# A change to a kernel

A Trainium2 kernel in raw Bass. Each change is traced through the code before it is run; then its result is given, and at the end why.

## The inputs

From the reference program:

~~~python
D_MODEL = 1024
BATCH = 1
SEQ = 512
DEPTH = 2
HEAD_DIM = 64
N_MEM = 256
MEM_HEADS = 4
CROSS_WIDTH = MEM_HEADS * HEAD_DIM
MIX_WIDTH = 12 * HEAD_DIM
ATTN_WIDTH = MIX_WIDTH + CROSS_WIDTH
EPS = 1e-6
NEG = -1e30
MLA_HEADS = 12
MLA_Q_RANK = 384
MLA_KV_RANK = 256
MLA_NOPE = 64
MLA_ROPE = 32
MLA_V = 64
MLA_QK = MLA_NOPE + MLA_ROPE
ROPE_THETA = 10000.0
Q_BLOCK = 128
MLA_IN = MLA_Q_RANK + MLA_KV_RANK + MLA_ROPE + CROSS_WIDTH
SWA_Q_HEADS = 12
SWA_KV_HEADS = 4
SWA_GROUP = SWA_Q_HEADS // SWA_KV_HEADS
WINDOW = 128
SWA_IN = (SWA_Q_HEADS + 2 * SWA_KV_HEADS) * HEAD_DIM + CROSS_WIDTH
D_FF = 4 * D_MODEL
N_MLA_LAYERS = (DEPTH + 1) // 2
N_SWA_LAYERS = DEPTH // 2
DEPTH_2 = 1
CONV_WIDTH_A = D_MODEL // 2
CONV_K = 3
N_HEADS = 8
N_KV_GROUPS = 2
HEADS_PER_GROUP = N_HEADS // N_KV_GROUPS
ATTN_WIDTH_2 = N_HEADS * HEAD_DIM
KV_WIDTH = N_KV_GROUPS * HEAD_DIM
CMP_BLOCK = 32
CMP_STRIDE = 16
SEL_BLOCK = 64
N_SEL = 16
WINDOW_2 = 512
N_NSA_BRANCH = 3
D_FF_2 = 2816
def setup_inputs(seed=0):
    out = dict(first_inputs(seed))
    for name, value in second_inputs(seed + 1).items():
        if name != "x":
            out[name + "_2"] = value
    return out
def setup_inputs(seed=0):
    import zlib
    import numpy as np
    out = dict(_drawn_inputs(seed))
    spreads = {}
    factors = {'attn_norm_g': 5.722,
     'mem_norm_g': 8.0,
     'mla_q_norm_g': 8.0,
     'mla_kv_norm_g': 8.0,
     'swa_sinks': 21.64,
     'norm1_g_2': 3.039,
     'q_norm_g_2': 31.841,
     'k_norm_g_2': 32.543,
     'cmp_k_pe_2': 23.021,
     'cmp_v_pe_2': 31.632,
     'norm2_g_2': 14.154,
     'ffn_conv_b_2': 20.921}
    for name, (base, spread) in spreads.items():
        noise = np.random.default_rng([zlib.crc32(name.encode()), seed]).standard_normal(out[name].shape)
        drawn = base * np.exp(spread * noise) if base else spread * noise
        out[name] = __import__('jax').numpy.asarray(drawn.astype(out[name].dtype))
    for name, factor in factors.items():
        out[name] = (out[name] * factor).astype(out[name].dtype)
    return out
~~~

## The kernel

This version passes the check below. Parts that the changes do not touch are left out, as marked.

~~~python
from contextlib import ExitStack
import numpy as np
import concourse.bass as bass
from concourse import mybir
F32 = mybir.dt.float32
F32R = mybir.dt.float32r
I32 = mybir.dt.int32
ALU = mybir.AluOpType
ACT = mybir.ActivationFunctionType
AXX = mybir.AxisListType.X
P = 128
S = 512
NT = S // P
D = 1024
# ... lines 15 to 21 stand in the diff
ROPE = 32
QK = HD + ROPE
KQ, KKV = 3, 2
NKV = 4
NH2 = 8
NG = 2
CMP = 32
NCMP = (S - CMP) // (CMP // 2) + 1
CH = 8
NCH = 4
FF2 = 22
# ... lines 33 to 39 stand in the diff
TWO_PI_1 = 6.28125
TWO_PI_2 = round((2 * np.pi - TWO_PI_1) * 2 ** 20) / 2 ** 20
TWO_PI_PARTS = [TWO_PI_1, TWO_PI_2, 2 * np.pi - TWO_PI_1 - TWO_PI_2]
PI_MAX = 3.1415925
SCALE = HD ** -0.5
MLA_SCALE = QK ** -0.5
# ... lines 46 to 54 left out
GAIN, NGAIN = columns([
# ... lines 56 to 58 left out
class Plan:
    def __init__(self):
        self.steps, self.tile0, self.out0 = {}, {}, {}
        self.tiles = self.outs = 0
# ... lines 63 to 128 left out
def over(fn, i, n=NCH):
    if isinstance(i, int):
        return fn(i)
    step = fn(1) - fn(0)
    assert all(fn(j) == fn(0) + j * step for j in range(n - 1))
    return i * step + fn(0) if step else fn(0)
class Order:
    def __init__(self, eng, sem):
        self.eng, self.sem, self.n, self.more = eng, sem, 0, 0
    def step(self, ins):
        ins.then_inc(self.sem, 1)
        self.n += 1
    def wait(self):
        self.eng.wait_ge(self.sem, self.more + self.n)
    def then(self, ins):
# ... lines 144 to 158 stand in the diff
    with ctx:
        def tensor(stack, name, shape, dt=F32):
            return stack.enter_context(nc.sbuf_tensor(name, shape, dt))
        X = tensor(ctx, "X", [P, KD, S])
        XH = tensor(ctx, "XH", [P, KD, S], F32R)
        XL = tensor(ctx, "XL", [P, KD, S], F32R)
        RAW = tensor(ctx, "RAW", [P, RING, TW])
        WH = tensor(ctx, "WH", [P, RING, TW], F32R)
        WL = tensor(ctx, "WL", [P, RING, TW], F32R)
        CT = tensor(ctx, "CT", [P, NCONST])
        GV = tensor(ctx, "GV", [P, NGAIN])
        ACC = tensor(ctx, "ACC", [P, S])
# ... lines 171 to 181 stand in the diff
            VM = tensor(block1, "VM", [P, 2, 2, MH * HD])
            PROB1 = tensor(block1, "PROB1", [P, 3, S])
            PT1 = tensor(block1, "PT1", [P, 2, S])
            QX = tensor(block1, "QX", [HD, MH, S])
            with ExitStack() as mla:
                V0 = tensor(mla, "V0", [P, NT, NH * HD])
                COS0 = tensor(mla, "COS0", [P, S])
                SIN0 = tensor(mla, "SIN0", [P, S])
# ... lines 190 to 206 left out
                DT = tensor(mlp, "DT", [P, 2, S])
            with ExitStack() as swa:
                Q1 = tensor(swa, "Q1", [HD, NH, S])
# ... lines 210 to 215 stand in the diff
            YAH = tensor(block2, "YAH", [P, 4, S], F32R)
            YAL = tensor(block2, "YAL", [P, 4, S], F32R)
            with ExitStack() as before:
# ... lines 219 to 228 left out
                with ExitStack() as q_k_v:
                    QN = tensor(q_k_v, "QN", [HD, NH2, S])
                    KN = tensor(q_k_v, "KN", [HD, 2, NG, S])
                    VN = tensor(q_k_v, "VN", [P, NT, 2 * P])
# ... lines 233 to 235 left out
                    GATE = tensor(q_k_v, "GATE", [P, NT, 24])
                    PROB2 = tensor(q_k_v, "PROB2", [P, 2, S])
                    PT2 = tensor(q_k_v, "PT2", [P, 2, S])
# ... lines 239 to 249 left out
        def signal(name):
            if name not in signals:
                signals[name] = ctx.enter_context(nc.semaphore(name))
            return signals[name]
# ... lines 254 to 256 left out
        drained = signal("drained")
# ... lines 258 to 262 left out
        def const(name, a=0, n=1):
            return CT[:, CONST[name] + a:CONST[name] + a + n]
        def gain(name, j=0):
            return GV[:, GAIN[name] + j:GAIN[name] + j + 1]
        IDENT, ONES, TRI = const("ident", 0, P), const("ones", 0, P), const("tri", 0, S)
# ... lines 268 to 274 stand in the diff
        def mix_tile(h, hi=None, lo=None):
            hi, lo = (XH, XL) if hi is None else (hi, lo)
            rows = slice(HD * (h % 2), HD * (h % 2) + HD)
# ... lines 278 to 284 stand in the diff
            units = []
            for h in range(NH):
                g = h // (NH // NKV)
# ... lines 288 to 298 stand in the diff
            for h in range(NH2):
                g = h // (NH2 // NG)
                for b in range(NT):
# ... lines 302 to 322 stand in the diff
            for u in units:
                u.head = h
                h += u.head_end is not None
        IN2 = []
        for o in [0, 1, 2, 3, 4, 5, 6, 7, 11, 15] + list(range(16, 28)):
            IN2.append(("out", o))
            after_out = {4: ("norm", 0), 5: ("rotate", 0), 6: ("norm", 1), 7: ("rotate", 1), 11: ("norm", 2),
                         15: ("rotate", 2), 16: ("norm", 3), 17: ("rotate", 3), 18: ("norm", 4),
# ... lines 331 to 336 left out
        def _(sp):
# ... lines 338 to 350 left out
            for m in range(KD):
                sp.wait_ge(drained, plan.out0["ffn_down"] + m + 1)
# ... lines 353 to 366 left out
        def _(pe):
# ... lines 368 to 371 left out
            def dense(steps_of, i, act, n_tok=S, token_major=(), ready=None, after=None, seen=None):
                seen = set() if seen is None else seen
                tiles_seen = set()
                first = steps_of(0 if not isinstance(i, int) else i)
                o0 = first[0][4]
                for j, (t, c, w, k, o, mark, start, stop) in enumerate(first):
# ... lines 378 to 386 left out
                    bank = BANK[o % RING]
# ... lines 388 to 400 left out
            def sums(norm, tokens=S):
                def step():
                    pe.wait_ge(added, SQUARES0[norm] + NORM_K[norm])
                    for t in range(tokens // P):
                        ins = pe.matmul(BANK[4][:, t:t + 1], ACC[:, blk(t)], ONES[:, 0:1], start=True, stop=True)
                    ins.then_inc(sums_done, 1)
                return step
            def scales(norm, tokens=S):
                def step():
                    n = NORM_NO[norm]
                    if n:
                        pe.wait_ge(scale_used, n)
                    pe.wait_ge(diag_done, n + 1)
                    pe.matmul(BANK[5][:, 0:tokens], ONES, ACC[:, 0:tokens], start=True, stop=True
                              ).then_inc(scale_done, 1)
                return step
            def attention(name, *ready):
                units, prob, pt = ATTENTION[name]
                for sem, value in ready:
                    pe.wait_ge(sem, value)
                n, ns, nt = len(units), len(SCORES), len(TURNED)
                for i in range(n + VALUE_LAG):
                    if i < n:
# ... lines 424 to 430 stand in the diff
                        u = units[j]
# ... lines 432 to 441 stand in the diff
                        u = units[j]
                        pe.wait_ge(signal(name + "_pt"), j + 1)
                        if u.head >= 2 and u.start and (j == 0 or units[j - 1].head != u.head):
                            pe.wait_ge(signal(name + "_lo"), u.head - 1)
                        for kb in range(u.nb):
                            w = min(P, u.nk - kb * P)
                            ins = pe.matmul(BANK[HEAD_OUT[u.head % 2]][0:HD, u.out_cols], u.values[kb],
                                            pt[j % len(pt)][0:w, blk(kb)],
                                            start=u.start and kb == 0, stop=u.stop and kb == u.nb - 1)
                        ins.then_inc(signal(name + "_values"), 1)
# ... lines 452 to 473 left out
            def rotate_key():
                pe.wait_ge(drained, plan.out0["in0"] + 6)
# ... lines 476 to 481 left out
            def rotate_query(h):
                def step():
                    pe.wait_ge(signal("q0_copied"), h + 1)
                    if h >= 2:
                        pe.wait_ge(signal("q0_rotated_read"), h - 1)
                    else:
                        pe.wait_ge(signal("key_placed"), 1)
                    pe.matmul(BANK[6 + h % 2][0:QK, :], const("rot96", 0, QK)[0:QK, :], TMP[0:QK, h % 2, :],
                              start=True, stop=True).then_inc(signal("q0_rotated"), 1)
                return step
            dense(lambda _: plan.steps["up0"], 0,
# ... lines 493 to 495 left out
                  after={14 + h + 1: [rotate_query(h)] for h in range(NH - 1)})
            rotate_query(NH - 1)()
            attention("mla", (drained, plan.out0["wo0"]), (signal("q0_done"), NH))
            dense(lambda _: plan.steps["wo0"], 0, operand(XH, XL), ready=heads_ready("mla"))
            mlp("mlp0")
# ... lines 501 to 507 stand in the diff
            scales("final")()
            def head_sums(j):
# ... lines 510 to 512 left out
                pe.matmul(BANK[6][:], const("head_ones", 0, P), ACC[:], start=True, stop=True
# ... lines 514 to 545 left out
            for what, j in IN2:
                if what == "out":
                    last = j
                else:
                    step = {"norm": head_sums, "rotate": head_rotate, "compress": compress}[what]
# ... lines 551 to 554 left out
            attention("nsa", (drained, plan.out0["merge"]), (signal("kc_done"), 1), (signal("gate_done"), NT),
# ... lines 556 to 575 left out
        def _(act):
            act.dma_start(CT[:], consts).then_inc(consts_in, 16)
            act.dma_start(GV[:], gains).then_inc(consts_in, 16)
# ... lines 579 to 582 left out
            def hi_part(tile_of, i, n_iter=NCH):
# ... lines 584 to 587 left out
                act.activation(WH[:, slot, :], RAW[:, slot, :], ACT.Copy).then_inc(hi_done, 1)
# ... lines 589 to 598 left out
            def square(norm, m, src, tokens=S):
                g = SQUARES0[norm] + m
                if g:
                    act.wait_ge(added, g)
                act.activation(SQ[:, 0:tokens], src, ACT.Square).then_inc(squared, 1)
            def std(norm, tokens=S):
                act.wait_ge(signal("var_done"), NORM_NO[norm] + 1)
                act.activation(STD[:, 0:tokens // P], VAR[:, 0:tokens // P], ACT.Sqrt).then_inc(std_done, 1)
# ... lines 607 to 623 stand in the diff
                        act.wait_ge(signal(name + "_turned"), j + 1)
                        if j >= len(pt):
                            act.wait_ge(signal(name + "_values"), j - len(pt) + 1)
                        w, cols = min(P, u.nk), u.nb * P
                        act.activation(pt[j % len(pt)][0:w, 0:cols], BANK[TURNED[j % len(TURNED)]][0:w, 0:cols],
                                       ACT.Copy).then_inc(signal(name + "_pt"), 1)
                    j = i - VALUE_LAG - 1
                    if j >= 0 and units[j].head_end:
                        u = units[j]
                        act.wait_ge(signal(name + "_values"), j + 1)
                        act.activation(u.head_end[0], BANK[HEAD_OUT[u.head % 2]][0:HD, :], ACT.Copy
                                       ).then_inc(signal(name + "_hi"), 1)
# ... lines 636 to 698 left out
            for m in range(KD):
                act.wait_ge(signal("mem_scaled"), m + 1)
                act.activation(MH_[:, m, :], TMP[:, m % 2, 0:NMEM], ACT.Copy).then_inc(signal("mem_hi"), 1)
# ... lines 702 to 706 left out
            def c_hi(first, n):
                for j in range(first, first + n):
                    act.wait_ge(signal("c_scaled"), j + 1)
                    act.activation(XH[:, j, :], TMP[:, j % 2, :], ACT.Copy).then_inc(signal("c_hi"), 1)
# ... lines 711 to 727 left out
            act.wait_ge(signal("c_lo"), KKV + KQ)
# ... lines 729 to 737 left out
            attention("mla")
            output_projection("wo0", "mlp0", "mlp0")
            mlp("mlp0", "in1", "attn1", "in1")
            act.dma_start(POSB1[:], pos_rows[0]).then_inc(signal("pos1_in"), 16)
            in1 = plan.out0["in1"]
            keep_ahead(in1)
# ... lines 744 to 749 stand in the diff
            act.dma_start(POSB2[:], pos_rows[1]).then_inc(signal("pos2_in"), 16)
            act.dma_start(W1[:], cmp_w1).then_inc(signal("w_cmp_in"), 16)
            act.dma_start(W2[:], cmp_w2).then_inc(signal("w_cmp_in"), 16)
# ... lines 753 to 764 left out
            def head_square(j):
# ... lines 766 to 770 left out
                act.activation(ACC[:], R32[:, j, :], ACT.Square).then_inc(signal("head_squares"), 1)
            last = 0
            for what, j in IN2:
                if what == "out":
# ... lines 775 to 782 left out
                    if j >= 18 and (j - 16) % 3 == 2:
                        m = (j - 16) // 3
                        act.wait_ge(signal("ya_done"), m + 1)
                        act.activation(YAH[:, m, :], PT2[:, m % 2, :], ACT.Copy).then_inc(signal("ya_hi"), 1)
                elif what == "norm":
                    act.wait_ge(signal("head_var"), j + 1)
                    act.activation(SQ[:], SQ[:], ACT.Sqrt).then_inc(signal("head_std"), 1)
                    if j < 5:
                        head_square(j + 1)
                elif what == "compress" and j == 1:
                    act.wait_ge(signal("cmp_bias"), 1)
                    for x_ in range(2):
                        act.activation(H1[:, x_, 0:2 * NCMP], BANK[4][0:HD, 64 * x_:64 * x_ + 2 * NCMP], ACT.Silu,
                                       bias=CB[0:HD, x_:x_ + 1]).then_inc(signal("cmp_silu"), 1)
                elif what == "compress" and j == 3:
                    act.wait_ge(signal("cmp_var"), 1)
                    act.activation(KC[:, 0:2 * NCMP], KC[:, 0:2 * NCMP], ACT.Sqrt).then_inc(signal("cmp_std"), 1)
            attention("nsa")
            mo = plan.out0["merge"]
            for m in range(KD):
                for g in range(2):
                    keep_ahead(mo + 4 * m + g)
                    act.wait_ge(drained, mo + 4 * m + g + 1)
                    act.activation(TMP[:, g, :], TMP[:, g, :], ACT.Sigmoid).then_inc(signal("merge_gate"), 1)
                keep_ahead(mo + 4 * m + 3)
                act.wait_ge(signal("mix_done"), m + 1)
                act.activation(MIXH[:, m, :], TMP[:, 0, :], ACT.Copy).then_inc(signal("mix_hi"), 1)
            output_projection("wo2", "norm2", "norm2")
            fo = plan.out0["ffn_up"]
            def ffn_body(i, keep, first=False):
                for j in range(2):
# ... lines 814 to 819 left out
                    act.activation(TMP[:, 1, :], TMP[:, 0, :], ACT.Silu, bias=b).then_inc(signal("silu_done"), 1)
                    keep(2 * j + 1)
                    act.wait_ge(signal("h2_done"), over(lambda c: 2 * c + j + 1, i, FF2 // 2 + 1))
                    dst = H2H[:, 2 * i + j, :] if isinstance(i, int) else \
                        H2H[:, bass.ds(i * 2 + j, 1), :].rearrange("p a n -> p (a n)")
                    act.activation(dst, SQ[:], ACT.Copy).then_inc(signal("h2_hi"), 1)
# ... lines 826 to 832 left out
        def _(dve):
            own = Order(dve, signal("dve_own"))
            def add_square(norm, m, tokens=S):
                g = SQUARES0[norm] + m
                dve.wait_ge(squared, g + 1)
                if m == 0:
                    ins = dve.tensor_copy(ACC[:, 0:tokens], SQ[:, 0:tokens])
                else:
# ... lines 841 to 847 stand in the diff
                                  ).then_inc(signal("var_done"), 1)
# ... lines 849 to 855 stand in the diff
            def scale_rows(norm, dst, tokens=S):
                n = NORM_NO[norm]
                dve.wait_ge(scale_done, n + 1)
                dve.tensor_copy(dst[:, 0:tokens], BANK[5][:, 0:tokens]).then_inc(scale_used, 1)
                dve.wait_ge(scale_used, n + 1)
            def x_lo(stage, norm_gain, m):
                dve.wait_ge(signal(stage + "_x_hi"), m + 1)
                dve.scalar_tensor_tensor(XL[:, m, :], X[:, m, :], gain(norm_gain, m), XH[:, m, :].bitcast(F32),
                                         ALU.mult, ALU.subtract).then_inc(signal(stage + "_x_lo"), 1)
# ... lines 865 to 878 stand in the diff
            def angles(pos, posf, inv, angle, turns, cos, sin, done):
                c1 = TWO_PI_PARTS
                own.then(dve.tensor_copy(posf, pos))
                own.then(dve.tensor_scalar(angle, posf, inv, None, ALU.mult))
                for dst, quarter in ((cos, 0.25), (sin, 0.0)):
                    own.then(dve.tensor_scalar(turns, angle, 1.0 / (2 * np.pi), quarter, ALU.mult, ALU.add))
                    own.then(dve.tensor_scalar(turns, turns, MAGIC, -MAGIC, ALU.add, ALU.add))
                    own.then(dve.scalar_tensor_tensor(dst, turns, -c1[0], angle, ALU.mult, ALU.add))
                    own.then(dve.scalar_tensor_tensor(dst, turns, -c1[1], dst, ALU.mult, ALU.add))
                    own.then(dve.scalar_tensor_tensor(dst, turns, -c1[2], dst, ALU.mult, ALU.add))
                    own.then(dve.tensor_scalar(dst, dst, 2 * np.pi * quarter, PI_MAX, ALU.add, ALU.min))
                    dve.tensor_scalar(dst, dst, -PI_MAX, None, ALU.max).then_inc(signal(done), 1)
            def attention(name):
                units, prob, pt = ATTENTION[name]
                n = len(units)
# ... lines 894 to 931 stand in the diff
                        hi, lo = u.head_end
                        dve.wait_ge(signal(name + "_hi"), u.head + 1)
                        dve.tensor_tensor(lo, BANK[HEAD_OUT[u.head % 2]][0:HD, :], hi.bitcast(F32), ALU.subtract
                                          ).then_inc(signal(name + "_lo"), 1)
            def output_projection(stage, norm, x_stage):
                o0 = plan.out0[stage]
                for m in range(KD + 1):
                    if m < KD:
                        bank = output(o0 + m)
                        dve.tensor_tensor(X[:, m, :], X[:, m, :], bank[:], ALU.add).then_inc(drained, 1)
# ... lines 942 to 997 left out
            def c_out(j):
                dve.tensor_tensor(C32[:, j, :], output(in0 + j)[:], RBC[:], ALU.mult).then_inc(drained, 1)
# ... lines 1000 to 1003 left out
            for m in range(KD + 1):
# ... lines 1005 to 1009 left out
                if m >= 1:
                    dve.wait_ge(signal("mem_hi"), m)
                    dve.wait_ge(signal("mem_scaled"), m)
                    dve.tensor_tensor(ML_[:, m - 1, :], TMP[:, (m - 1) % 2, 0:NMEM], MH_[:, m - 1, :].bitcast(F32),
# ... lines 1014 to 1016 left out
            c_out(3)
            c_out(4)
# ... lines 1019 to 1026 stand in the diff
                    if j < first + n:
                        if j >= 2:
                            dve.wait_ge(signal("c_lo"), j - 1)
                        dve.scalar_tensor_tensor(TMP[:, j % 2, :], C32[:, j, :], gain(norm, j - first), ACC[:],
                                                 ALU.mult, ALU.mult).then_inc(signal("c_scaled"), 1)
                    if j > first:
# ... lines 1033 to 1036 left out
            def mem_out(o):
                l, q = o // 4, o % 4
                if q < 2:
                    both_halves(memo + o, KM[:, l, :, :], q)
                else:
                    dve.tensor_copy(VM[:, l, q - 2, :], output(memo + o)[:, 0:MH * HD]).then_inc(drained, 1)
            scale_columns("c_kv", P * KKV)
            scale_rows("c_kv", ACC)
            c_scale("c_kv", 0)
            mem_out(0)
# ... lines 1047 to 1053 stand in the diff
            c_scale("c_q", KKV)
            for o in range(4, 8):
                mem_out(o)
            dve.wait_ge(signal("sines0"), 2)
            own.step(dve.memset(COS0[0:HD, :], 1.0))
            own.then(dve.memset(SIN0[0:HD, :], 0.0))
# ... lines 1060 to 1071 left out
            for b in range(NT):
                dve.tensor_copy(V0[:, b, S:NH * HD], output(up0 + 6 + b)[:, 0:NH * HD - S]).then_inc(drained, 1)
            for b in range(NT):
                dve.tensor_copy(V0[:, b, 0:S], output(up0 + 10 + b)[:]).then_inc(drained, 1)
# ... lines 1076 to 1094 left out
            in1 = plan.out0["in1"]
            scale_columns("in1", D)
            scale_rows("in1", RBC)
            for m in range(2):
                both_halves(in1 + m, K1, m, RBC)
            for b in range(NT):
                dve.tensor_scalar(V1[:, b, :], output(in1 + 2 + b)[:, 0:NKV * HD], RCOL[:, b:b + 1], None, ALU.mult
# ... lines 1102 to 1109 stand in the diff
                                           POSQ[:, b:b + 1], ALU.mult, ALU.add))
            own.wait()
            for b in range(NT):
                lo_ = P if b == 0 else 0
                ins = dve.tensor_tensor(DIST[:, b, lo_:2 * P], DIST[:, b, lo_:2 * P], const("band", lo_, 2 * P - lo_),
                                        ALU.add)
                if b < NT - 1:
# ... lines 1117 to 1126 stand in the diff
            scale_columns("final", D)
            scale_rows("final", RBC)
            for m in range(KD):
                dve.scalar_tensor_tensor(X[:, m, :], X[:, m, :], gain("final", m), RBC[:], ALU.mult, ALU.mult
# ... lines 1131 to 1133 left out
                    x_lo("in2", "norm1", m - 1)
            dve.wait_ge(signal("x_normed"), KD)
            add_square("norm1", KD - 1)
# ... lines 1137 to 1142 stand in the diff
            in2 = plan.out0["in2"]
            def in2_out(o):
                if o == 11 or o == 15:
                    for b in range(NT):
                        bank = output(in2 + o - 3 + b)
                        dst = VN[:, b, :] if o == 11 else GATE[:, b, :]
                        dve.tensor_scalar(dst, bank[:, 0:dst.shape[-1]], RCOL[:, b:b + 1], None, ALU.mult
                                          ).then_inc(drained, 1)
                    return
                bank = output(in2 + o)
                if o < 2:
                    for g in range(NG):
                        rows = slice(HD * g, HD * g + HD)
                        own.step(dve.tensor_tensor(KCS[0:HD, o, g, :], bank[rows, :], RBC[rows, :], ALU.mult))
                        ins = dve.tensor_tensor(KCS[HD:P, o, g, 0:S - 1], bank[rows, 1:S], RBC[rows, 1:S], ALU.mult)
# ... lines 1158 to 1160 left out
                elif o < 8:
                    dve.tensor_tensor(R32[:, o - 2, :], bank[:], RBC[:], ALU.mult).then_inc(drained, 1)
                else:
# ... lines 1164 to 1166 left out
                    dve.tensor_tensor(PROB2[:, (0, 1, 1)[q], :], bank[:], RBC[:], ALU.mult).then_inc(drained, 1)
# ... lines 1168 to 1180 left out
            def convolve(dst, src, tap, done=None):
                own.then(dve.tensor_scalar(dst, src[:, 0:S], tap(0), None, ALU.mult))
                own.then(dve.scalar_tensor_tensor(dst, src[:, 1:S + 1], tap(1), dst, ALU.mult, ALU.add))
                ins = dve.scalar_tensor_tensor(dst, src[:, 2:S + 2], tap(2), dst, ALU.mult, ALU.add)
# ... lines 1185 to 1188 left out
            def head_norm(j):
# ... lines 1190 to 1192 left out
                dve.tensor_scalar(SQ[:], BANK[6][:], 1.0 / HD, EPS, ALU.mult, ALU.add).then_inc(signal("head_var"), 1)
# ... lines 1194 to 1197 left out
            def head_rotated(j):
# ... lines 1199 to 1203 left out
                dve.tensor_tensor(TMP[:, 1, :], BANK[7][:], SIN2[:], ALU.mult).then_inc(signal("head_rotated_read"), 1)
# ... lines 1205 to 1207 left out
                for half in range(2):
                    rows = slice(HD * half, HD * half + HD)
                    dst = KN[:, j, half, :] if j < 2 else QN[:, 2 * (j - 2) + half, :]
                    ins = dve.tensor_tensor(dst, R32[rows, j, :], TMP[rows, 1, :], ALU.add)
# ... lines 1212 to 1214 left out
            def compress(step):
                w = 2 * NCMP
                if step == 1:
                    dve.wait_ge(signal("cmp_hidden"), 1)
                    dve.tensor_copy(CB[0:HD, :], BANK[4][0:HD, 128:130]).then_inc(signal("cmp_bias"), 1)
# ... lines 1220 to 1241 left out
            dve.wait_ge(signal("gate_done"), NT)
            attention("nsa")
            mo = plan.out0["merge"]
            for m in range(KD):
                if m:
                    dve.wait_ge(signal("mix_lo"), m)
                for g in range(2):
                    dve.tensor_tensor(TMP[:, g, :], output(mo + 4 * m + g)[:], RBC[:], ALU.mult).then_inc(drained, 1)
                for g in range(2):
                    bank = output(mo + 4 * m + 2 + g)
                    dve.wait_ge(signal("merge_gate"), 2 * m + g + 1)
                    dve.tensor_tensor(TMP[:, g, :], TMP[:, g, :], bank[:], ALU.mult).then_inc(drained, 1)
                dve.wait_ge(drained, mo + 4 * m + 4)
                dve.tensor_tensor(TMP[:, 0, :], TMP[:, 0, :], TMP[:, 1, :], ALU.add).then_inc(signal("mix_done"), 1)
# ... lines 1256 to 1261 left out
            def ffn_body(i, first=False):
                n_iter = FF2 // 2 + 1
                for j in range(2):
# ... lines 1265 to 1280 left out
                    dve.tensor_tensor(SQ[:], BANK[(fo + 2 * j + 1) % RING][:], RBC[:], ALU.mult).then_inc(drained, 1)
                    dve.wait_ge(drained, over(lambda c: out_of(c, 1) + 1, i, n_iter))
                    dve.wait_ge(signal("silu_done"), over(lambda c: 2 * c + j + 1, i, n_iter))
                    dve.tensor_tensor(SQ[:], SQ[:], TMP[:, 1, :], ALU.mult).then_inc(signal("h2_done"), 1)
# ... lines 1285 to 1289 left out
                    dve.tensor_tensor(lo, SQ[:], hi.bitcast(F32), ALU.subtract).then_inc(signal("h2_lo"), 1)
            own.wait()
# ... lines 1292 to 1298 left out
            for m in range(KD):
                bank = output(plan.out0["ffn_down"] + m)
                dve.tensor_tensor(X[:, m, :], X[:, m, :], bank[:], ALU.add).then_inc(drained, 1)
def units(w, n_k, width=P):
    n = w.shape[1] // width
    return w.reshape(n_k, P, n, width).transpose(2, 0, 1, 3).reshape(n * n_k, P, width)
def tiles(blocks, per_tile):
    n, _, width = blocks.shape
# ... lines 1307 to 1312 left out
def weight_stream(a):
# ... lines 1314 to 1335 left out
    nq, nk = NH * HD, NKV * HD
# ... lines 1337 to 1353 left out
        for half in range(2):
# ... lines 1355 to 1376 left out
    return np.ascontiguousarray(np.concatenate([out[name] for name in GAIN], axis=1))
def constants():
    p, c = np.arange(P)[:, None], np.arange(P)[None, :]
    def rotation(first, half, n):
        r = np.zeros((P, P), np.float32)
        for run in range(first, first + n * 2 * half, 2 * half):
            for d in range(half):
                r[run + half + d, run + d] = -1.0
                r[run + d, run + half + d] = 1.0
        return r
    def inverse_frequencies(half, at):
        f = np.float32(10000.0) ** (-(np.arange(half, dtype=np.float32) * np.float32(2.0)) / np.float32(2 * half))
        return np.where(at >= 0, f.astype(np.float32)[at % half], 0).astype(np.float32)[:, None]
# ... lines 1390 to 1403 stand in the diff
def kernel(**inputs):
    import concourse.bacc as bacc
    from concourse.bass_utils import run_bass_kernel_spmd
    a = {name: np.asarray(v) for name, v in inputs.items()}
    def feature_major(v):
        return np.ascontiguousarray(v[0].T.reshape(KD, P, -1).transpose(1, 0, 2))
    positions = np.stack([a["positions"][0], a["positions_2"][0]])
# ... lines 1411 to 1426 left out
~~~

## The check

Each version is built for the chip and then run in the instruction-level simulator with its race detector on. The run must end, and the outputs must be finite and agree with the reference within bounds. A version can fail by a data race, a semaphore race, a deadlock, NaN or inf, wrong values, a read of memory that it has not written, or a refusal by the build. The simulator fills memory that was never written with NaN and refuses most reads of bytes that still belong to an earlier tile. The race detector takes semaphore waits and drains, with what follows from them, as order. Queue order serves between TensorE's matmuls and transposes, except in the row-tile case below; on another engine it does not order a compute instruction's write after an earlier compute instruction's read, whatever the distance. It also counts as data races, when nothing orders them, two engines on one PSUM bank and 32-partition quadrant, reads included; two matmuls from different row tiles of one tiling mode into one bank and quadrant; and two Pool instructions in which different Q7 cores both read or both write the same 16 partitions, the cores being counted from each operand's start partition. A wait on an engine's compute instruction covers its earlier compute instructions. Most reads of SBUF or PSUM bytes last written under another tensor's name are refused, padding included.

## Change 1, to the kernel above

~~~diff
--- before.py
+++ after.py
@@ -15,7 +15,7 @@
 KD = D // P
 NMEM = 256
 EPS = 1e-6
-NEG = -1e30
+MASKED = 1e30
 HD = 64
 NH = 12
 MH = 4
@@ -33,7 +33,7 @@
 FF2P = 24
 RING = 4
 AHEAD = 3
-TURN_LAG, VALUE_LAG = 3, 5
+TURN_LAG, VALUE_LAG = 4, 6
 UPT = 8
 TW = UPT * P
 MAGIC = float(1.5 * 2 ** 23)
@@ -144,15 +144,17 @@
         self.step(ins)
         self.wait()
 class Unit:
-    def __init__(self, q, k, nk, mask, scale, values, out_cols, start=True, stop=True, head_end=None,
-                 bias=None, sink=None, weight=None):
-        self.q, self.k, self.nk, self.mask, self.scale = q, k, nk, mask, scale
+    def __init__(self, q, k, nk, mask, values, out_cols, start=True, stop=True, head_end=None,
+                 first=0, sink=False, weight=None):
+        self.q, self.k, self.nk, self.mask = q, k, nk, mask
         self.values = values
         self.out_cols = out_cols
         self.start, self.stop = start, stop
         self.head_end = head_end
-        self.bias, self.sink, self.weight = bias, sink, weight
+        self.weight = weight
         self.nb = -(-nk // P)
+        self.keys = slice(first, first + nk)
+        self.terms = slice(first, first + nk + sink)
 def program(nc, stream, gains, consts, x, mem, pos_rows, pos_cols, cmp_w1, cmp_w2, out):
     plan = PLAN
     ctx = ExitStack()
@@ -171,11 +173,11 @@
         SQ = tensor(ctx, "SQ", [P, S])
         TMP = tensor(ctx, "TMP", [P, 2, S])
         RBC = tensor(ctx, "RBC", [P, S])
-        SM = tensor(ctx, "SM", [P, 48])
+        SM = tensor(ctx, "SM", [P, 54])
         POSI = tensor(ctx, "POSI", [P, 2, NT], I32)
         VAR, STD, RCOL, POSQ = SM[:, 0:4], SM[:, 4:8], SM[:, 8:12], SM[:, 12:16]
-        MX, NM, SUM, RS = SM[:, 16:20], SM[:, 20:24], SM[:, 24:28], SM[:, 28:32]
-        SINK8, CB = SM[:, 32:44], SM[:, 44:46]
+        LEAST, SUM, RS = SM[:, 16:24], SM[:, 24:32], SM[:, 32:40]
+        SINK, CB = SM[:, 40:52], SM[:, 52:54]
         BANK = [ctx.enter_context(nc.psum_tensor(f"bank{i}", [P, S], F32)) for i in range(8)]
         with ExitStack() as block1:
             KM = tensor(block1, "KM", [HD, 2, MH, NMEM])
@@ -210,6 +212,7 @@
                 K1 = tensor(swa, "K1", [HD, NKV, S])
                 V1 = tensor(swa, "V1", [P, NT, NKV * HD])
                 DIST = tensor(swa, "DIST", [P, NT, 2 * P])
+                BIAS = tensor(swa, "BIAS", [P, 2, NT, 2 * P + 1])
                 POSB1 = tensor(swa, "POSB1", [P, S], I32)
                 POSF1 = tensor(swa, "POSF1", [P, S])
         with ExitStack() as block2:
@@ -268,7 +271,7 @@
         def blk(t, n=1):
             return slice(t * P, (t + n) * P)
         def cross_units(layer):
-            return [Unit(QX[:, h, blk(b)], KM[:, layer, h, :], NMEM, TRI[:, 0:NMEM], SCALE,
+            return [Unit(QX[:, h, blk(b)], KM[:, layer, h, :], NMEM, TRI[:, 0:NMEM],
                          [VM[:, layer, kb, h * HD:(h + 1) * HD] for kb in range(2)], blk(b),
                          head_end=mix_tile(NH + h) if b == NT - 1 else None)
                     for h in range(MH) for b in range(NT)]
@@ -278,7 +281,7 @@
             return hi[rows, h // 2, :], lo[rows, h // 2, :]
         def mla_units():
             return [Unit(QT0[:, h, blk(b)], KT0[:, h, 0:(b + 1) * P], (b + 1) * P, TRI[:, S - (b + 1) * P:S],
-                         MLA_SCALE, [V0[:, kb, h * HD:(h + 1) * HD] for kb in range(b + 1)], blk(b),
+                         [V0[:, kb, h * HD:(h + 1) * HD] for kb in range(b + 1)], blk(b),
                          head_end=mix_tile(h) if b == NT - 1 else None)
                     for h in range(NH) for b in range(NT)] + cross_units(0)
         def swa_units():
@@ -288,11 +291,11 @@
                 for b in range(NT):
                     kb0 = max(b - 1, 0)
                     nk = (b + 1 - kb0) * P
+                    first = 2 * P - nk
                     units.append(Unit(
-                        Q1[:, h, blk(b)], K1[:, g, kb0 * P:kb0 * P + nk], nk, None, SCALE,
+                        Q1[:, h, blk(b)], K1[:, g, kb0 * P:kb0 * P + nk], nk, BIAS[:, h % 2, b, first:],
                         [V1[:, kb, g * HD:(g + 1) * HD] for kb in range(kb0, b + 1)], blk(b),
-                        head_end=mix_tile(h) if b == NT - 1 else None,
-                        bias=(DIST[:, b, 2 * P - nk:2 * P], const("slopes", h)), sink=SINK8[:, h:h + 1]))
+                        head_end=mix_tile(h) if b == NT - 1 else None, first=first, sink=True))
             return units + cross_units(1)
         def nsa_units():
             units = []
@@ -302,21 +305,21 @@
                     def weight(branch):
                         return GATE[:, b, 3 * h + branch:3 * h + branch + 1]
                     units.append(Unit(QN[:, h, blk(b)], KC[:, g * NCMP:(g + 1) * NCMP], NCMP,
-                                      const("cmp_mask", b * 32, NCMP), SCALE,
+                                      const("cmp_mask", b * 32, NCMP),
                                       [VC[0:NCMP, g * HD:(g + 1) * HD]], blk(b), stop=False, weight=weight(0)))
                     for br in range(2):
                         units.append(Unit(
                             QN[:, h, blk(b)], KN[:, br, g, 0:(b + 1) * P], (b + 1) * P, TRI[:, S - (b + 1) * P:S],
-                            SCALE, [VN[:, kb, br * P + g * HD:br * P + (g + 1) * HD] for kb in range(b + 1)], blk(b),
+                            [VN[:, kb, br * P + g * HD:br * P + (g + 1) * HD] for kb in range(b + 1)], blk(b),
                             start=False, stop=br == 1, weight=weight(1 + br),
                             head_end=mix_tile(h, YBH, YBL) if b == NT - 1 and br == 1 else None))
             return units
         def ring(*tensors):
             return [t[:, j, :] if len(t.shape) == 3 else t[:] for t in tensors
                     for j in range(t.shape[1] if len(t.shape) == 3 else 1)]
-        ATTENTION = {"mla": (mla_units(), ring(PROB1, ACC, SQ), ring(PT1, TMP)),
-                     "swa": (swa_units(), ring(PROB1, ACC, SQ), ring(PT1, TMP)),
-                     "nsa": (nsa_units(), ring(PROB2, ACC, SQ), ring(PT2, TMP))}
+        ATTENTION = {"mla": (mla_units(), ring(PROB1, ACC, SQ), ring(PT1, TMP[:, 0:1, :])),
+                     "swa": (swa_units(), ring(PROB1, ACC, SQ), ring(PT1, TMP[:, 0:1, :])),
+                     "nsa": (nsa_units(), ring(PROB2, ACC, SQ, TMP[:, 1:2, :]), ring(PT2, TMP[:, 0:1, :]))}
         SCORES, TURNED, HEAD_OUT = (0, 1, 2), (3, 4, 7), (5, 6)
         for units, _, _ in ATTENTION.values():
             h = 0
@@ -424,7 +427,7 @@
                         u = units[i]
                         if i >= ns:
                             pe.wait_ge(signal(name + "_biased"), i - ns + 1)
-                        pe.matmul(BANK[SCORES[i % ns]][:, 0:u.nk], u.q, u.k, start=True, stop=True
+                        pe.matmul(BANK[SCORES[i % ns]][:, u.keys], u.q, u.k, start=True, stop=True
                                   ).then_inc(signal(name + "_scores"), 1)
                     j = i - TURN_LAG
                     if 0 <= j < n:
@@ -432,10 +435,10 @@
                         pe.wait_ge(signal(name + "_prob"), j + 1)
                         if j >= nt:
                             pe.wait_ge(signal(name + "_pt"), j - nt + 1)
+                        row = prob[j % len(prob)][:, u.keys]
                         for kb in range(u.nb):
                             w = min(P, u.nk - kb * P)
-                            ins = pe.transpose(BANK[TURNED[j % nt]][0:w, blk(kb)],
-                                               prob[j % len(prob)][:, kb * P:kb * P + w], IDENT)
+                            ins = pe.transpose(BANK[TURNED[j % nt]][0:w, blk(kb)], row[:, kb * P:kb * P + w], IDENT)
                         ins.then_inc(signal(name + "_turned"), 1)
                     j = i - VALUE_LAG
                     if 0 <= j:
@@ -501,7 +504,7 @@
             dense(lambda _: plan.steps["in1"], 0, operand(XH, XL), token_major={2 + b: b for b in range(NT)},
                   ready=lambda o, k, i: (signal("in1_x_lo"), k + 1, k),
                   after={0: [sums("in1")], 1: [scales("in1")]})
-            attention("swa", (drained, plan.out0["wo1"]), (signal("dist_done"), 1))
+            attention("swa", (drained, plan.out0["wo1"]), (signal("column_zeroed"), len(SCORES)))
             dense(lambda _: plan.steps["wo1"], 0, operand(XH, XL), ready=heads_ready("swa"))
             mlp("mlp1")
             sums("final")()
@@ -607,17 +610,23 @@
             def x_hi(stage, norm_gain, m):
                 act.activation(XH[:, m, :], X[:, m, :], ACT.Copy, scale=gain(norm_gain, m)
                                ).then_inc(signal(stage + "_x_hi"), 1)
+            def write_bias(h):
+                act.activation(BIAS[:, h % 2, :, 0:2 * P], DIST[:], ACT.Copy, scale=const("slopes", h)
+                               ).then_inc(signal("bias_written"), 1)
+                act.activation(BIAS[:, h % 2, :, 2 * P], ONES[:, 0:NT], ACT.Copy, scale=SINK[:, h:h + 1]
+                               ).then_inc(signal("bias_written"), 1)
             def attention(name):
                 units, prob, pt = ATTENTION[name]
                 n = len(units)
                 for i in range(n + VALUE_LAG + 1):
                     if i < n:
                         u = units[i]
-                        row = prob[i % len(prob)][:, 0:u.nk + (u.sink is not None)]
-                        act.wait_ge(signal(name + "_negmax"), i + 1)
-                        act.activation(row, row, ACT.Exp, scale=u.scale,
-                                       bias=NM[:, i % 4:i % 4 + 1], accum_out=SUM[:, i % 4:i % 4 + 1]
-                                       ).then_inc(signal(name + "_exp"), 1)
+                        row, c = prob[i % len(prob)][:, u.terms], i % 8
+                        act.wait_ge(signal(name + "_biased"), i + 1)
+                        act.activation(row, row, ACT.Exp, scale=-1.0, bias=LEAST[:, c:c + 1],
+                                       accum_out=SUM[:, c:c + 1]).then_inc(signal(name + "_exp"), 1)
+                        if name == "swa" and i % NT == 0 and 1 <= i // NT < NH - 1:
+                            write_bias(i // NT + 1)
                     j = i - TURN_LAG
                     if 0 <= j < n:
                         u = units[j]
@@ -744,6 +753,9 @@
             std("in1")
             for o in range(14):
                 keep_ahead(in1 + o)
+            act.wait_ge(signal("dist_done"), 1)
+            write_bias(0)
+            write_bias(1)
             attention("swa")
             output_projection("wo1", "mlp1", "mlp1")
             mlp("mlp1", "final", None, None)
@@ -841,7 +853,7 @@
                     dve.wait_ge(added, g)
                     ins = dve.tensor_tensor(ACC[:, 0:tokens], ACC[:, 0:tokens], SQ[:, 0:tokens], ALU.add)
                 ins.then_inc(added, 1)
-            def scale_columns(norm, width, tokens=S):
+            def scale_columns(norm, width, tokens=S, factor=1.0):
                 n, nt = NORM_NO[norm], tokens // P
                 dve.wait_ge(sums_done, n + 1)
                 dve.tensor_scalar(VAR[:, 0:nt], BANK[4][:, 0:nt], 1.0 / width, EPS, ALU.mult, ALU.add
@@ -849,7 +861,7 @@
                 dve.wait_ge(std_done, n + 1)
                 own.then(dve.reciprocal(RCOL[:, 0:nt], STD[:, 0:nt]))
                 for t in range(nt):
-                    ins = dve.tensor_scalar(ACC[:, blk(t)], IDENT, RCOL[:, t:t + 1], None, ALU.mult)
+                    ins = dve.tensor_scalar(ACC[:, blk(t)], IDENT, RCOL[:, t:t + 1], factor, ALU.mult, ALU.mult)
                     if t < nt - 1:
                         own.step(ins)
                 ins.then_inc(diag_done, 1)
@@ -865,14 +877,15 @@
             def output(o):
                 dve.wait_ge(products_done, plan.out_mark[o])
                 return BANK[o % RING]
-            def both_halves(o, dst, j, by=None):
+            def both_halves(o, dst, j, by=None, factor=1.0):
                 bank = output(o)
                 for half in range(2):
                     rows = slice(HD * half, HD * half + HD)
                     if by is None:
                         ins = dve.tensor_copy(dst[:, 2 * j + half, :], bank[rows, 0:dst.shape[-1]])
                     else:
-                        ins = dve.tensor_tensor(dst[:, 2 * j + half, :], bank[rows, :], by[rows, :], ALU.mult)
+                        ins = dve.scalar_tensor_tensor(dst[:, 2 * j + half, :], bank[rows, :], factor, by[rows, :],
+                                                       ALU.mult, ALU.mult)
                     if not half:
                         own.step(ins)
                 ins.then_inc(drained, 1)
@@ -894,38 +907,29 @@
                 for i in range(n + VALUE_LAG + 2):
                     if i < n:
                         u = units[i]
-                        c = i % 4
-                        bank, row = BANK[SCORES[i % len(SCORES)]], prob[i % len(prob)]
+                        row = prob[i % len(prob)]
                         dve.wait_ge(signal(name + "_scores"), i + 1)
                         if i >= len(prob):
                             dve.wait_ge(signal(name + "_turned"), i - len(prob) + 1)
-                        if u.bias:
-                            dist, slope = u.bias
-                            dve.scalar_tensor_tensor(row[:, 0:u.nk], dist, slope, bank[:, 0:u.nk],
-                                                     ALU.mult, ALU.add).then_inc(signal(name + "_biased"), 1)
-                            own.step(dve.tensor_copy(row[:, u.nk:u.nk + 1], u.sink))
-                            dve.wait_ge(signal(name + "_biased"), i + 1)
-                            own.wait()
-                            own.then(dve.reduce_max(MX[:, c:c + 1], row[:, 0:u.nk + 1], AXX))
-                        else:
-                            dve.tensor_tensor_reduce(row[:, 0:u.nk], bank[:, 0:u.nk], u.mask, 1.0, -3e38,
-                                                     ALU.add, ALU.max, MX[:, c:c + 1]
-                                                     ).then_inc(signal(name + "_biased"), 1)
-                            dve.wait_ge(signal(name + "_biased"), i + 1)
-                        dve.tensor_scalar(NM[:, c:c + 1], MX[:, c:c + 1], -u.scale, None, ALU.mult
-                                          ).then_inc(signal(name + "_negmax"), 1)
-                    if 1 <= i <= n:
-                        u = units[i - 1]
-                        c = (i - 1) % 4
-                        dve.wait_ge(signal(name + "_exp"), i)
-                        own.then(dve.reciprocal(RS[:, c:c + 1], SUM[:, c:c + 1]))
-                        row = prob[(i - 1) % len(prob)][:, 0:u.nk]
+                        if name == "swa" and i < NH * NT and i % NT == 0:
+                            dve.wait_ge(signal("bias_written"), 2 * (i // NT + 1))
+                        dve.tensor_tensor_reduce(row[:, u.terms], BANK[SCORES[i % len(SCORES)]][:, u.terms], u.mask,
+                                                 1.0, 3e38, ALU.add, ALU.min, LEAST[:, i % 8:i % 8 + 1]
+                                                 ).then_inc(signal(name + "_biased"), 1)
+                    if 2 <= i < n + 2:
+                        u, c = units[i - 2], (i - 2) % 8
+                        row = prob[(i - 2) % len(prob)][:, u.keys]
+                        own.wait()
                         if u.weight is not None:
                             dve.tensor_scalar(row, row, RS[:, c:c + 1], u.weight, ALU.mult, ALU.mult
                                               ).then_inc(signal(name + "_prob"), 1)
                         else:
                             dve.tensor_scalar(row, row, RS[:, c:c + 1], None, ALU.mult
                                               ).then_inc(signal(name + "_prob"), 1)
+                    if 1 <= i <= n:
+                        c = (i - 1) % 8
+                        dve.wait_ge(signal(name + "_exp"), i)
+                        own.step(dve.reciprocal(RS[:, c:c + 1], SUM[:, c:c + 1]))
                     j = i - VALUE_LAG - 2
                     if j >= 0 and units[j].head_end:
                         u = units[j]
@@ -1019,8 +1023,8 @@
             add_square("c_kv", 0)
             add_square("c_kv", 1)
             dve.tensor_tensor(KR[HD:QK, :], output(in0 + 5)[HD:QK, :], RBC[HD:QK, :], ALU.mult).then_inc(drained, 1)
-            both_halves(in0 + 6, QX, 0, RBC)
-            both_halves(in0 + 7, QX, 1, RBC)
+            both_halves(in0 + 6, QX, 0, RBC, -SCALE)
+            both_halves(in0 + 7, QX, 1, RBC, -SCALE)
             def c_scale(norm, first):
                 n = NORM_K[norm]
                 for j in range(first, first + n + 1):
@@ -1047,7 +1051,7 @@
             for j in range(KQ):
                 add_square("c_q", j)
             mem_out(1)
-            scale_columns("c_q", P * KQ)
+            scale_columns("c_q", P * KQ, factor=-MLA_SCALE)
             mem_out(2)
             mem_out(3)
             scale_rows("c_q", ACC)
@@ -1102,8 +1106,9 @@
                                   ).then_inc(drained, 1)
             dve.wait_ge(signal("pos1_in"), 16)
             own.step(dve.tensor_copy(POSQ, POSI[:, 0, :]))
-            own.step(dve.tensor_scalar(SINK8, GV[:, GAIN["sinks"]:GAIN["sinks"] + NH], 1.0 / SCALE, None, ALU.mult))
+            own.step(dve.tensor_scalar(SINK, GV[:, GAIN["sinks"]:GAIN["sinks"] + NH], -1.0, None, ALU.mult))
             own.then(dve.tensor_copy(POSF1[:], POSB1[:]))
+            own.step(dve.memset(DIST[:, 0, 0:P], 0.0))
             for b in range(NT):
                 lo_, k0 = (P, 0) if b == 0 else (0, (b - 1) * P)
                 own.step(dve.tensor_scalar(DIST[:, b, lo_:2 * P], POSF1[:, k0:k0 + 2 * P - lo_], -1.0,
@@ -1117,10 +1122,13 @@
                     own.step(ins)
             ins.then_inc(signal("dist_done"), 1)
             for m in range(6):
-                both_halves(in1 + 6 + m, Q1, m, RBC)
+                both_halves(in1 + 6 + m, Q1, m, RBC, -SCALE)
             for m in range(2):
-                both_halves(in1 + 12 + m, QX, m, RBC)
-            dve.wait_ge(signal("dist_done"), 1)
+                both_halves(in1 + 12 + m, QX, m, RBC, -SCALE)
+            dve.wait_ge(drained, in1 + 14)
+            for b in SCORES:
+                dve.memset(BANK[b][:, 2 * P:2 * P + 1], 0.0).then_inc(signal("column_zeroed"), 1)
+            dve.wait_ge(signal("column_zeroed"), len(SCORES))
             attention("swa")
             output_projection("wo1", "mlp1", "mlp1")
             mlp("mlp1", "final", None, None)
@@ -1137,6 +1145,7 @@
             x_lo("in2", "norm1", KD - 1)
             dve.wait_ge(signal("pos2_in"), 16)
             own.step(dve.memset(UP[:, 0:2], 0.0))
+            own.step(dve.tensor_scalar(gain("q"), gain("q"), -SCALE, None, ALU.mult))
             angles(POSB2[:], POSF2[:], const("inv_nsa"), PROB2[:, 0, :], PROB2[:, 1, :], COS2[:], SIN2[:], "angles2")
             scale_columns("norm1", D)
             scale_rows("norm1", RBC)
@@ -1390,14 +1399,14 @@
     rows = np.arange(P)
     end = np.arange(32) * (CMP // 2) + CMP - 1
     t = np.arange(S).reshape(NT, P).T
-    cmp_mask = np.where((end[None, None, :] <= t[:, :, None]) & (np.arange(32) < NCMP)[None, None, :], 0, NEG)
+    cmp_mask = np.where((end[None, None, :] <= t[:, :, None]) & (np.arange(32) < NCMP)[None, None, :], 0, MASKED)
     out = {
-        "tri": np.concatenate([np.zeros((P, S - P)), np.where(c <= p, 0, NEG)], axis=1),
+        "tri": np.concatenate([np.zeros((P, S - P)), np.where(c <= p, 0, MASKED)], axis=1),
         "ident": np.eye(P), "ones": np.ones((P, P)), "rot96": rotation(HD, ROPE // 2, 1),
         "head_ones": p // HD == c // HD, "rot128": rotation(0, HD // 2, 2),
-        "band": np.concatenate([np.where(c > p, 0, -NEG), np.where(c <= p, 0, -NEG)], axis=1),
+        "band": np.concatenate([np.where(c > p, 0, MASKED), np.where(c <= p, 0, MASKED)], axis=1),
         "cmp_mask": cmp_mask.reshape(P, NT * 32), "cmp_valid": t >= CMP - 1,
-        "slopes": np.broadcast_to(-8.0 * 2.0 ** (-8.0 * (np.arange(NH) + 1.0) / NH), (P, NH)),
+        "slopes": np.broadcast_to(2.0 ** (-8.0 * (np.arange(NH) + 1.0) / NH), (P, NH)),
         "inv_mla": inverse_frequencies(ROPE // 2, np.where((rows >= HD) & (rows < QK), (rows - HD) % (ROPE // 2), -1)),
         "inv_nsa": inverse_frequencies(HD // 2, rows % (HD // 2))}
     return np.ascontiguousarray(np.concatenate([out[name].astype(np.float32) for name in CONST], axis=1))
~~~

### Trace

1. Hunks in order.
- NEG becomes MASKED = +1e30; TURN_LAG, VALUE_LAG go from 3, 5 to 4, 6.
- Unit gains `keys` and `terms`, and loses scale and bias.
- SM grows to 54 columns; LEAST, SUM and RS get 8 slots each; SINK is 40:52, CB 52:54.
- New BIAS [P, 2, 4, 257] in the swa scope; swa units take `BIAS[:, h % 2, b, first:]` as mask.
- Rings: mla/swa prob 5, pt 3; nsa prob 5 (with TMP[:, 1]), pt 3.
- PE: scores go to `u.keys`, transposes read `u.keys`, swa waits `column_zeroed` >= 3.
- ACT: `write_bias`, Exp with scale -1 and bias LEAST, waiting `_biased`.
- DVE: `factor` in scale_columns and both_halves; one min-reduce; reciprocal at lag 1, normalise at lag 2.
- SINK = -sinks; memset of DIST[:, 0, 0:P]; memsets of column 256 in banks 0 to 2; `gain("q")` times -SCALE.
- Constants: mask signs and slopes.

2. Does the arithmetic agree? Queries carry -scale, so row = -s·qk + mask, LEAST is its minimum, and Exp(-row + LEAST) is exp(z - max z). Masked entries give exp(-1e30) = 0. For swa, the old term was SCALE·(-8·slope·dist) = -slope·dist, and the new row holds +slope·dist, negated by Exp. The sink column is 0 + (-sink), giving exp(sink - max). A fully masked cmp row was uniform before and is uniform now. In scale_columns the factor reaches ACC only, and RCOL stays unscaled. The readers of `gain("q")` are left out.

3. Do shapes fit? For b = 0: nk = 128, first = 128, keys 128:256, terms 128:257, mask width 257 - 128 = 129. For b >= 1: first = 0, terms 0:257, mask 257. Cross units have terms 0:256. The DVE reduce has one PSUM input and one SBUF input. DIST[:, 0, 0:128] is memset, then covered by `own.wait()` before the band add that raises `dist_done`, which ACT waits for. SINK is covered by the `own.then` that follows it.

4. Is bank column 256 safe? The memsets follow `dve.wait_ge(drained, in1 + 14)`, so the DVE's reads of banks 0 to 2 are complete. PE starts swa after `column_zeroed` >= 3, and DVE waits for the same value. Score matmuls write at most columns 0:256, and the Trainium skill, PSUM — Partial Sum Buffer, states that `first_mm` clears bits and not data, so the zero survives all 48 units.

5. Can DVE read BIAS early? `bias_written` is raised only by ACT, twice per head, in head order 0, 1, then i // 4 + 1 for i = 4 .. 40 (heads 2 to 11). DVE waits 2 at i = 0, 4 at i = 4, 24 at i = 44; the total is 24. Every read follows its write.

6. Can ACT overwrite BIAS too soon? At i = 4, `write_bias(2)` overwrites slot 0, read by units 0 to 3. ACT has waited `_biased` >= 5, which covers them. At i = 40, head 11 replaces head 9 (units 36 to 39) behind `_biased` >= 41. The earlier ACT write of that slot is ordered too: DVE waited on `bias_written` before the reduce that ACT waits for.

7. Does the longer lag deadlock? DVE step i waits `_turned` >= i - 4, the transpose of unit i - 5, issued at PE step i - 1. That needs `_prob` of unit i - 5, from DVE step i - 3. PE step i needs `_biased` of unit i - 3 and `_prob` of unit i - 4 (DVE step i - 2). ACT step i copies unit i - 4, waiting `_values` >= i - 6, unit i - 7, issued at PE step i - 1. PE's values of unit i - 6 need the copy of ACT step i - 2. All of these point backwards.

8. Head ends. DVE's `_lo` for a head ending at unit e is issued at step e + 8, ACT's `_hi` at e + 7. PE waits for it at the first unit of head + 2, e + 5 for four-unit heads, at PE step e + 11. DVE step e + 8 needs scores and turned only from PE steps up to e + 8. DVE's loop runs to n + 7, which reaches j = n - 1; ACT's to n + 6 does likewise. `bias_written` for head h comes at ACT step 4(h - 1), well before DVE step 4h.

9. Statistic slots, period 8. LEAST[i % 8] is rewritten at unit i after `_turned` of unit i - 5, which follows `_prob`, `own.wait()`, the reciprocal and `_exp` of unit i - 5, covering Exp of i - 8. SUM[c] is rewritten by Exp i after `_biased` i; that reduce was issued after an `own.wait()` covering the reciprocal of unit i - 8 (DVE step i - 7). RS[c] at step i + 1 overwrites what the normalise of unit i - 8 read; step i + 1 waited `_turned` of unit i - 4, which follows `_prob` of i - 4. For the tail step n, step n - 1's wait on unit n - 6 covers unit n - 9. The normalise of unit i - 2 reads RS and the row behind `own.wait()` for step i - 1's reciprocal, itself behind `_exp`.

10. Prob ring. The reduce for unit i overwrites the slot of unit i - 5 after its `_turned`, which also implies its Exp and normalise, including sink column 256.

11. New nsa use of TMP[:, 1] as a DVE-written prob slot (index 4). The earlier readers are DVE's head_rotated adds, so a write after a read on one engine needs a semaphore. Unit 4's reduce waits `nsa_scores` >= 5, and PE's start waits `drained` >= out0["merge"], a DVE increment whose position after the last head_rotated depends on the left-out tail of IN2; the printed list runs outputs to 27, past the rotate steps shown. After attention, merge's write to TMP[:, 1] follows `output(...)` on `products_done`, PE matmuls queued behind all transposes, which follow `_prob`.

12. The in-place `gain("q")` scaling is an `own.step`, covered by the first `own.then` in `angles`. Between consecutive attentions the slots are separated by the dense stages and their waits. The last `own.step` reciprocal is waited at step n + 1.

13. Space. BIAS adds 2·4·257·4 = 8224 bytes in the swa scope, beside Q1 24576, K1 8192, V1 4096, DIST 4096 and the positions 4096. The sibling mla scope holds V0 12288, COS0 and SIN0 4096, plus the left-out QT0, KT0 and C32; the total cannot be formed, and the swa scope does not appear to be the peak. BIAS is written in full under its own name before any read; ordering against earlier owners of those bytes runs through `dist_done`.

14. Weighing. No certain fault was found. The riskiest new access is `write_bias(i // NT + 1)` overwriting a BIAS half while DVE reduces from the other; `act.wait_ge(signal(name + "_biased"), i + 1)` closes it. Residual risk lies in the strided ACT write to BIAS column 256, the PSUM memset and left-out lines. The version is expected to pass.

Verdict before the run: it passes the check (chance of passing: 80 in 100).

### Result

The version passed the check.

## Why change 1 passed

A near version failed with a data race:

~~~text
PsumBankConflict: PSUM bank conflict (core 0): PE WRITE(bank0) and the earlier DVE WRITE(bank0) both use PSUM bank 0, partitions 0-31, and nothing orders them: the earlier instruction is DVE instruction #684 and engine PE is only synchronized with DVE instructions through #683.
Prior Instruction I-13173 : DVE Memset wait:S[drained]>=128 out=[dt.float32@bank0_set+256:[[512, 128], [1, 1]]] mode=Const constant=0  update:S[dve_own]++1
[cut]
~~~

From that version to this one:

~~~diff
--- before.py
+++ after.py
@@ -505,5 +505,5 @@
                   ready=lambda o, k, i: (signal("in1_x_lo"), k + 1, k),
                   after={0: [sums("in1")], 1: [scales("in1")]})
-            attention("swa", (drained, plan.out0["wo1"]), (signal("dist_done"), 1))
+            attention("swa", (drained, plan.out0["wo1"]), (signal("column_zeroed"), len(SCORES)))
             dense(lambda _: plan.steps["wo1"], 0, operand(XH, XL), ready=heads_ready("swa"))
             mlp("mlp1")
@@ -1128,5 +1128,6 @@
             dve.wait_ge(drained, in1 + 14)
             for b in SCORES:
-                own.then(dve.memset(BANK[b][:, 2 * P:2 * P + 1], 0.0))
+                dve.memset(BANK[b][:, 2 * P:2 * P + 1], 0.0).then_inc(signal("column_zeroed"), 1)
+            dve.wait_ge(signal("column_zeroed"), len(SCORES))
             attention("swa")
             output_projection("wo1", "mlp1", "mlp1")
~~~

The most exposed addition is the zeroing of the sink column, `dve.memset(BANK[b][:, 2 * P:2 * P + 1], 0.0)`, in banks 0, 1 and 2, which the swa score matmuls write next. The deciding rule is the check's: two engines on one PSUM bank and quadrant race unless a semaphore orders them, even on disjoint columns; the Trainium skill, PSUM — Partial Sum Buffer, states the same for trn2.

In the near version the memsets raised only `dve_own`, which DVE alone waits on. PE's printed waits, `(drained, plan.out0["wo1"])` and `(signal("dist_done"), 1)`, are met by DVE instructions issued before the memsets. The message shows this: the Memset I-13173 at `bank0_set+256` is DVE instruction #684, and PE is synchronized only through #683. The PE write is not printed; it is likely the score matmul of swa unit 0, columns 128:256 of bank 0.

In this version each memset raises `column_zeroed`, and PE enters with `(signal("column_zeroed"), len(SCORES))`, value 3, so all three banks are zeroed before any score matmul. `dve.wait_ge(signal("column_zeroed"), len(SCORES))` orders DVE's own read of column 256. Dropping `dist_done` from PE costs nothing, since PE does not read DIST; ACT waits for it before `write_bias(0)`. A chip execution is not run.

The trace in hindsight. Step 4 decided it: "PE starts swa after `column_zeroed` >= 3" is the wait the near version lacked. Step 14 ranked the `write_bias` overwrite as riskiest and left the PSUM memset as residual, whereas the near version's fault lay at the memset.

Steps 2 (readers of `gain("q")`), 11 (tail of IN2, last `head_rotated`) and 13 (space total, earlier owners of the BIAS bytes) rested on left-out lines. The pass settles these for the build and the simulator, along with the strided ACT write to BIAS column 256.

To carry over: when a change adds a VectorE write into a PSUM bank and quadrant that matmuls write next, even one spare column, check that TensorE is ordered after that write, directly or through another engine's wait, for example by a wait on a semaphore raised by that write or a later VectorE compute instruction; a semaphore only VectorE waits on does not hold TensorE back.
